# A change to a kernel

A Trainium2 kernel in Tile. Each change is traced through the code before it is run; then its result is given, and at the end why.

## The inputs

From the reference program:

~~~python
D_MODEL = 1024
BATCH = 1
SEQ = 512
DEPTH = 2
D_MIX = D_MODEL
CONV_W = D_MIX // 4
CONV_K = 31
POOL_W = D_MIX // 4
POOL_WINDOWS = (2, 4, 8, 16)
POOL_G = 4
POOL_GW = POOL_W // POOL_G
HEAD_DIM = 64
ATTN_W = D_MIX // 2
N_HEADS = ATTN_W // HEAD_DIM
IDX_HEADS = 4
IDX_DIM = 64
TOPK_MAX = 256
Q_BLOCK = 128
ROPE_THETA = 10000.0
PLE_DIM = 256
EPS = 1e-6
SPLITS = (CONV_W, CONV_W, CONV_W,
          POOL_W, POOL_W,
          ATTN_W, ATTN_W, ATTN_W, ATTN_W,
          IDX_HEADS * IDX_DIM, IDX_DIM, IDX_HEADS)
D_IN = 3 * CONV_W + 2 * POOL_W + 4 * ATTN_W + IDX_HEADS * IDX_DIM + IDX_DIM + IDX_HEADS
N_META = 16
H_A = 4
QK_NOPE = 128
QK_ROPE = 64
V_DIM = 128
Q_LORA = 256
KV_LORA = 128
H_B = 8
N_B = 64
RW = H_B * N_B
DECAY_LORA = 64
AAA_LORA = 64
GATE_LORA = 128
VRES_LORA = 32
RWKV_GN_EPS = 64e-5
MIX = H_A * V_DIM + RW
MLA_COLS = Q_LORA + KV_LORA + QK_ROPE
RWKV_COLS = 3 * RW + 2 * DECAY_LORA + 2 * AAA_LORA + GATE_LORA
IN_COLS = MLA_COLS + RWKV_COLS
def setup_inputs(seed=0):
    out = dict(first_inputs(seed))
    for name, value in second_inputs(seed + 1).items():
        if name != "x":
            out[name + "_2"] = value
    return out
def setup_inputs(seed=0):
    import zlib
    import numpy as np
    out = dict(_drawn_inputs(seed))
    spreads = {}
    factors = {'conv_dw_b': 4.052,
     'conv_ln_b': 8.0,
     'conv_pw_b': 4.11,
     'pool_b': 4.48,
     'mla_q_norm_2': 8.0,
     'mla_kv_norm_2': 4.697,
     'mla_out_norm_2': 6.317,
     'rwkv_w2_2': 4.129,
     'rwkv_k_k_2': 8.0,
     'rwkv_k_a_2': 4.715,
     'rwkv_gn_g_2': 8.0,
     'rwkv_gn_b_2': 8.0,
     'rwkv_v0_2': 3.174,
     'rwkv_v1_2': 2.749,
     'rwkv_v2_2': 2.78,
     'moe_b_group_2': 8.0,
     'moe_b_expert_2': 8.0}
    for name, (base, spread) in spreads.items():
        noise = np.random.default_rng([zlib.crc32(name.encode()), seed]).standard_normal(out[name].shape)
        drawn = base * np.exp(spread * noise) if base else spread * noise
        out[name] = __import__('jax').numpy.asarray(drawn.astype(out[name].dtype))
    for name, factor in factors.items():
        out[name] = (out[name] * factor).astype(out[name].dtype)
    return out
~~~

## The kernel

This version passes the check below. Parts that the changes do not touch are left out, as marked.

~~~python
import math
from contextlib import ExitStack
import numpy as np
import concourse.bass as bass
import concourse.tile as tile
from concourse import mybir
F32 = mybir.dt.float32
F32R = mybir.dt.float32r
I32 = mybir.dt.int32
AF = mybir.ActivationFunctionType
ALU = mybir.AluOpType
AX = mybir.AxisListType
PSUM = bass.MemoryType.PSUM
DRAM = bass.MemoryType.DRAM
D = 1024
S = 512
NM = 16
L2 = 528
HALF = 264
# ... lines 20 to 46 left out
ROWS = 576
TT = [(0, 16), (16, 128), (144, 128), (272, 128), (400, 128)]
# ... lines 49 to 51 left out
    for t, (t0, n) in enumerate(TT):
# ... lines 53 to 57 left out
def shape_constants2():
# ... lines 59 to 76 left out
    for lev in range(3, 6):
# ... lines 78 to 80 left out
        for d in range(2):
            T = low if (d == 0) == (lev < 5) else low.T
# ... lines 83 to 154 left out
class K:
    def __init__(self, tc, A, es):
        self.tc, self.nc, self.A = tc, tc.nc, A
        self.dr = es.enter_context(tc.tile_pool(name="dr", bufs=1, space=DRAM))
# ... lines 159 to 166 left out
    def t(self, tag, shape, bufs, dt=F32):
        self.n += 1
        return self.sb.tile(list(shape), dt, tag=tag, name=f"{tag}_{self.n}", bufs=bufs)
    def ps(self):
        self.n += 1
        return self.pp.tile([128, 512], F32, tag="ps", name=f"ps_{self.n}", bufs=self.nps)
# ... lines 173 to 175 left out
    def w8(self):
        return self.g_tile("w8", [128, 2304], self.NW)
# ... lines 178 to 181 left out
    def sm(self):
        return self.t("sm", [128, 8], 24)
# ... lines 184 to 201 left out
    def load_cols(self, w, c0, n, kt=8):
        t = self.w8()
        v = t[:, :kt * n].rearrange("p (k c) -> p k c", k=kt)
        self.nc.sync.dma_start(v, w[:, c0:c0 + n].rearrange("(k p) c -> p k c", p=128))
        return v
    def evac(self, out, ps, eng="v"):
# ... lines 208 to 256 left out
        ps = self.ps()
# ... lines 258 to 262 left out
        ps = self.ps()
# ... lines 264 to 277 left out
    def first_layer(self, l, h):
        nc, A = self.nc, self.A
# ... lines 280 to 290 left out
        def normed(t):
            nt = self.b4()
            nc.vector.scalar_tensor_tensor(nt, h[t], rs[:, t:t + 1], grow, op0=ALU.mult, op1=ALU.mult)
            return nt
# ... lines 295 to 298 left out
        ps = self.zT(wk, 0, nT, 68)
# ... lines 300 to 378 left out
        yT = [None] * 4 + [self.a() for _ in range(4)]
# ... lines 380 to 391 left out
        def dense():
# ... lines 393 to 410 left out
            for j in range(2):
# ... lines 412 to 426 left out
                for half in range(2):
                    r = slice(half * 64, half * 64 + 64)
                    sm = sums[(2, 4, 8, 16)[2 * j + half]]
# ... lines 430 to 462 left out
            cs = []
# ... lines 464 to 483 left out
        taps, fill = conv_taps(), dense()
        credit = 0.0
        for t in range(4):
            nk = (t + 1) * 128
            for hp in range(4):
                mx, nb, sm, rc = self.sm(), self.sm(), self.sm(), self.sm()
# ... lines 490 to 519 left out
                while credit > 0 and fill is not None:
                    c = next(fill, "end")
                    if c == "end":
                        fill = None
                    else:
                        credit -= c
        for _ in fill or ():
# ... lines 527 to 530 left out
        for j in (2, 3, 0, 1, 4, 5, 6, 7):
            nc.scalar.activation(yh[:, j], yT[j], AF.Copy)
            (nc.vector if j > 3 else nc.gpsimd).tensor_tensor(yl[:, j], yT[j], yh[:, j].bitcast(F32), op=ALU.subtract)
        for c in range(4):
            wt = self.split_cols(A["w_out"][l], c * 256, 256)
            cc = slice(c * 256, c * 256 + 256)
# ... lines 537 to 542 left out
        hT = self.transposed(lambda t: h[t])
# ... lines 544 to 546 left out
        for c in range(4):
            wt = self.split_cols(A["ple_gate_w"][l], c * 256, 256)
            for t in range(4):
                cc = slice(c * 256, c * 256 + 256)
# ... lines 551 to 553 left out
                for kk in range(8):
                    self.mm3(pg[:, :256], [x[:, kk, t * 128:(t + 1) * 128] for x in hT], [x[:, kk] for x in wt], kk == 0, kk == 7)
# ... lines 556 to 560 left out
    def psa(self, tag, bufs):
        self.n += 1
        return self.pp.tile([128, 512], F32, tag=tag, name=f"{tag}_{self.n}", bufs=bufs)
# ... lines 564 to 570 left out
    def first_block(self):
        nc = self.nc
        h = []
        for t in range(4):
            x = self.b4()
            nc.sync.dma_start(x, self.A["x"][t * 128:(t + 1) * 128])
            h.append(x)
        self.constants("const1", W1C, CONST1.shape[1])
        for l in range(2):
# ... lines 580 to 599 stand in the diff
        r = self.row_tile()
        self.nc.sync.dma_start(r[:, :n], src.to_broadcast([128, n]))
        return r
    def stats(self, q, x, n, st):
        nc = self.nc
        mean, sq, va, rs = [st[:n, i:i + 1] for i in range(2, 6)]
        nc.vector.tensor_scalar(mean, st[:n, 0:1], st[:n, 1:2], -1.0 / D, op0=ALU.add, op1=ALU.mult)
        nc.scalar.activation(q[:n], x[:n], AF.Square, bias=mean, accum_out=sq)
        nc.gpsimd.tensor_scalar(va, sq, 1.0 / D, 1e-5, op0=ALU.mult, op1=ALU.add)
        self.rsq(rs, va)
    def normed(self, q, x, n, st):
        self.nc.vector.tensor_scalar(q[:n], x[:n], st[:n, 2:3], st[:n, 5:6], op0=ALU.add, op1=ALU.mult)
    @staticmethod
    def staged(tiles, *stages):
        for i in range(len(tiles) + len(stages) - 1):
            for k, f in enumerate(stages):
                if 0 <= i - k < len(tiles):
                    f(tiles[i - k])
    def scaled(self, out, q, n, g, b, fast=False):
        nc = self.nc
        nc.vector.tensor_tensor(out[:n], q[:n], g[:n], op=ALU.mult)
# ... lines 621 to 627 stand in the diff
        hT, hs = self.hT_tiles(), self.rows_in_dram(0)
# ... lines 629 to 635 stand in the diff
            else:
                nc.sync.dma_start(x[:n], A["meta"])
                nc.scalar.activation(q[:n], x[:n], AF.Copy, accum_out=st[:n, 0:1])
            self.stats(q, x, n, st)
        def second(t):
            x, q, st = T[t]
            self.normed(q, x, TT[t][1], st)
            self.turned(q, t)
        def third(t):
            t0, n = TT[t]
            x, q, st = T[t]
            self.transposed2(hT, t)
            self.scaled(x, q, n, g, b)
            nc.sync.dma_start(hs[t0:t0 + n], x[:n])
        self.staged(range(5), first, second, third)
        return [hT[k // 2][:, k % 2] for k in range(8)], hs
    def rows_in_dram(self, j):
        return self.dr.tile([L2, D], F32, tag=f"hs{j}", name=f"hs{j}", bufs=1)
    def hT_tiles(self):
        return [self.gy() for _ in range(4)]
    def angles(self):
        nc = self.nc
        self.csd = self.dr.tile([2, 128, L2], F32, tag="csd", name="csd", bufs=1)
        pi = self.t("posi", [128, 512], 1, I32)
# ... lines 660 to 678 left out
        for j, x in enumerate((k, a)):
# ... lines 680 to 682 left out
    def turned(self, q, t):
        n = TT[t][1]
        self.tps[t] = [self.ps(), self.ps()]
        for i in range(8):
            self.nc.tensor.transpose(self.tps[t][i // 4][:, i % 4 * n:(i % 4 + 1) * n], q[:n, i * 128:(i + 1) * 128],
                                     self.c("ident")[:n, :n])
    def transposed2(self, hT, t):
        nc = self.nc
        t0, n = TT[t]
        for i in range(8):
            o, z = hT[i // 2][:, i % 2, t0:t0 + n], self.tps[t][i // 4][:, i % 4 * n:(i % 4 + 1) * n]
            if i % 2:
                nc.scalar.activation(o, z, AF.Identity, scale=self.pc("ng", i), bias=self.pc("nb", i))
            else:
                nc.vector.tensor_scalar(o, z, self.pc("ng", i), self.pc("nb", i), op0=ALU.mult, op1=ALU.add)
    def halves(self, lhs, rhs, m=128, start=True, stop=True, ps=None):
        ps = ps or [self.ps(), self.ps()]
        for k, (a, b) in enumerate(zip(lhs, rhs)):
# ... lines 701 to 704 left out
    def lnexp2(self, ps, scale, eps, out=None):
        nc = self.nc
        r = self.u()[:, :L2] if out is None else out
# ... lines 708 to 715 left out
    def proj_weights(self, l, tiles):
        wt = self.w8()[:, :2048].rearrange("p (j k c) -> p j k c", j=2, k=8)
        for j, i in enumerate(tiles):
            src = self.A["w_kpe"][l] if i == 3 else self.A["w_in_2"][l][:, (i * 128 if i < 3 else i * 128 - 64):][:, :128]
            self.nc.sync.dma_start(wt[:, j], src.rearrange("(k p) c -> p k c", p=128))
        return [wt[:, j] for j in range(len(tiles))]
    def proj_tile(self, w, hT):
        return self.halves([w[:, k] for k in range(8)], hT, ps=[self.sc(), self.sc()])
# ... lines 724 to 728 left out
    def shifted(self, i, w, hT):
        nc = self.nc
        ps = self.proj_tile(w, hT)
# ... lines 732 to 734 left out
        nc.vector.scalar_tensor_tensor(u[:, 1:], p[:, :-1], self.pc("mup", i), u[:, 1:], op0=ALU.mult, op1=ALU.add)
        nc.vector.scalar_tensor_tensor(u[:, :-1], p[:, 1:], self.pc("mun", i), u[:, :-1], op0=ALU.mult, op1=ALU.add)
# ... lines 737 to 743 stand in the diff
            for xs in ((i, 4 + i), (8 + i,)):
                if xs[0] in self.done:
                    continue
                ws = self.proj_weights(l, [4 + x for x in xs])
                for x, w in zip(xs, ws):
                    self.shifted(x, w, hT)
                    self.done.add(x)
                    yield 7.2
            if i == 1:
                for j in range(2):
                    ws = self.proj_weights(l, [2 * j, 2 * j + 1])
                    for x, w in enumerate(ws):
                        z = self.u()[:, :L2]
                        ps = self.proj_tile(w, hT)
                        self.both(z, ps)
                        nc.sync.dma_start(att[j, x], z)
# ... lines 760 to 766 stand in the diff
        w = self.u()[:, :L2]
        for x in range(2):
            xs = slice(x * HALF, (x + 1) * HALF)
            nc.vector.tensor_tensor(w[:, xs], ps[x][:, :HALF], sin[:, xs], op=ALU.mult)
        nc.gpsimd.tensor_tensor(o, z, cos, op=ALU.mult)
        nc.gpsimd.tensor_tensor(o, o, w, op=ALU.add)
    def rms_rows(self, tiles, gains, width):
        nc = self.nc
        sq = [self.u()[:, :L2] for _ in tiles]
# ... lines 776 to 780 left out
    def mla_inputs(self, l, att):
        nc, A = self.nc, self.A
# ... lines 783 to 786 left out
        for x, z in enumerate((cos, sin)):
# ... lines 788 to 791 left out
        yield 1.8
        self.rms_rows([ckv], [self.pc("kvn")], 128)
        yield 0.9
        wt = self.w8()
        uq = wt[:, :1536].rearrange("p (k c) -> p k c", k=2)
        nc.sync.dma_start(uq, A["w_uq"][l].rearrange("(k p) c -> p k c", p=128))
        self.qkd = self.dr.tile([4, 128, 2, L2], F32, tag="qkd", name=f"qkd_{l}", bufs=1)
        self.vd = self.dr.tile([L2, 512], F32, tag="vd", name=f"vd_{l}", bufs=1)
# ... lines 800 to 806 left out
        for j in range(2):
            z = up([uq[:, k, 512 + j * 128:640 + j * 128] for k in range(2)], cq, self.qpe[:, j])
            self.rope2(z, z, cos, sin)
            yield 3.0
# ... lines 811 to 820 left out
        for t, (t0, n) in enumerate(TT):
# ... lines 822 to 832 left out
    def mla(self, l, yd, last):
# ... lines 834 to 839 left out
        def scores(h, t):
            t0, n = TT[t]
# ... lines 842 to 849 left out
            sm, p = self.sm(), self.u()
# ... lines 851 to 862 left out
        def values(h, t, ps, o, p, dg):
            t0, n = TT[t]
# ... lines 865 to 883 left out
        for i, (h, t) in enumerate(units):
# ... lines 885 to 894 left out
            if i + 2 < len(units):
                ahead.append(scores(*units[i + 2]))
            values(h, t, *ahead.pop(0))
            yield 3.9
            if t < 4:
                continue
# ... lines 901 to 904 left out
            nc.sync.dma_start(yd[h], out)
            yield 1.0
# ... lines 907 to 921 left out
    def residual_values(self, l):
        nc, A = self.nc, self.A
        v1 = self.u()[:, :128].rearrange("p (k c) -> p k c", k=4)
        nc.sync.dma_start(v1, A["rwkv_v1"][l - 1].rearrange("(k p) c -> p k c", p=128))
        vl = self.big()
        self.v2, self.vlow = vl[:32, :512], vl[:32, 512:512 + L2]
        nc.sync.dma_start(self.v2, A["rwkv_v2"][l - 1])
        ps = [self.ps(), self.ps()]
        for i in range(4):
            vv = self.u()[:, :L2]
            nc.sync.dma_start(vv, self.rw[8 + i])
# ... lines 933 to 939 stand in the diff
        mup, mun = [self.pv2[:, P2[k]:P2[k] + 15] for k in ("mup", "mun")]
        nc.vector.tensor_tensor(self.mu0, mup, mun, op=ALU.add)
        nc.vector.tensor_scalar(self.mu0, self.mu0, -1.0, 1.0, op0=ALU.mult, op1=ALU.add)
        if l == 0:
            self.vfirst = self.dr.tile([4, 128, L2], F32, tag="vfirst", name="vfirst", bufs=1)
        first = (12, 0, 4, 8, 13, 14) if l == 0 else (12, 0, 4, 13, 8, 9, 10, 11, 14)
        low = [None] * 3
        self.side = self.dr.tile([5, 128, L2], F32, tag="side", name=f"side_{l}", bufs=1)
        self.done = set()
        for j in range(0, len(first), 2):
            for i, w in zip(first[j:j + 2], self.proj_weights(l, [4 + x for x in first[j:j + 2]])):
                u = self.shifted(i, w, hT)
# ... lines 952 to 959 left out
                    nc.sync.dma_start(self.side[4], u)
        self.v2 = self.vlow = None
# ... lines 962 to 971 stand in the diff
            while fill is not None and (n > 0 or all(x == "end" for x in state)):
                c = next(fill, "end")
                if c is None:
                    break
                if c == "end":
                    fill = None
                else:
                    n -= c
            for i, g in enumerate(pairs):
                if state[i] == "end":
                    continue
                if i and not self.RULES[state[i]](state[i - 1], state[i - 2] if i > 1 else "end"):
                    continue
                while not {i, 4 + i, 8 + i} <= self.done:
# ... lines 986 to 992 stand in the diff
             "invert": lambda a, b: a in ("double", "chain", "end") and b in ("chain", "end"),
             "double": lambda a, b: a in ("chain", "end") and b == "end",
             "chain": lambda a, b: True}
    PS = (4, 0)
    RATE = 3.8
    def rwkv_pair(self, l, i, low, v2, vlow, yd):
        nc, A = self.nc, self.A
        cs = slice(i * 128, (i + 1) * 128)
# ... lines 1001 to 1003 left out
        for j, k in enumerate(("rwkv_w2", "rwkv_a2")):
            for d in range(2):
                nc.sync.dma_start(wl[d * 64:d * 64 + 64, j, d], A[k][l][d * 64:d * 64 + 64, cs])
        rk = self.big()[:, :2 * L2].rearrange("p (j t) -> p j t", j=2)
        nc.sync.dma_start(rk, self.rw[i:i + 5:4].rearrange("j p t -> p j t"))
        R, Kk = rk[:, 0], rk[:, 1]
        vk = self.big()
# ... lines 1011 to 1016 left out
        else:
            vf, t = self.u()[:, :L2], self.u()[:, :L2]
            nc.sync.dma_start(vf, self.vfirst[i])
            ps = self.halves([v2[:, cs]], [vlow[:32]])
# ... lines 1021 to 1031 left out
        yield "go"
# ... lines 1033 to 1041 left out
        for d in range(2):
            x = self.big().rearrange("p (s n) -> p s n", s=2)
            kr.append(x)
            lw, P = x[:, 0], x[:, 1]
# ... lines 1046 to 1087 left out
        ps = self.halves([self.c("ones64")], [bonus])
        for x in range(2):
            xs = slice(x * HALF, (x + 1) * HALF)
# ... lines 1091 to 1094 left out
        ps, p8 = self.ps(), self.ps()
# ... lines 1096 to 1111 left out
        D, E = [self.t(x, [128, 2, 9, 8], 2) for x in ("d8", "e8")]
# ... lines 1113 to 1152 left out
        T, Sx = self.big(), self.big()
# ... lines 1154 to 1199 left out
        def products(g, left, right):
            ps = self.ps()
            for b in self.blocks(g):
                q, _, o = self.place(*b)
# ... lines 1204 to 1245 left out
        pc, py = self.ps(), self.ps()
# ... lines 1247 to 1249 left out
        for s in range(9):
# ... lines 1251 to 1253 left out
            with self.tc.high_priority(offset=self.AHEAD):
# ... lines 1255 to 1292 left out
                else:
                    nc.scalar.activation(UV[qs, s].rearrange("p d n -> p (d n)"), pu[qs, :256], AF.Copy, scale=-1.0)
                    for d, hh in four:
                        hs = slice(hh * 64, hh * 64 + 64)
                        nc.tensor.matmul(pH[hs, d * 64:d * 64 + 64], BT[d][:, s, hs], UV[:, s, d, hs], start=True, stop=True)
                    for hh in range(2):
                        hs = slice(hh * 64, hh * 64 + 64)
                        nc.vector.tensor_tensor(Hn[hs, :, hs], Hn[hs, :, hs], pH[hs].rearrange("p (d n) -> p d n", d=2), op=ALU.add)
            for hh in range(2):
                hs = slice(hh * 64, hh * 64 + 64)
                for d in range(2):
                    c = cc[d]
                    if c:
                        mm = [(UV[:, s, d, hs], GC[d][:, hh, s])]
                        if s:
                            mm.append((H[:, d, hs], kr[d][:, 1, c * 64:c * 64 + 64]))
                        for a, b in mm:
                            nc.tensor.matmul(py[hs, (c - 1) * 64:c * 64], a, b, start=s == 0, stop=s == 8 and b is mm[-1][1])
                if s == 8:
                    mm = [(UV[:, 0, 0, hs], GC[0][:, hh, 0, 48:]), (UV[:, 8, 1, hs], GC[1][:, hh, 8, 48:]),
                          (H[:, 1, hs], kr[1][:, 1, 48:64])]
                    for j, (a, b) in enumerate(mm):
                        nc.tensor.matmul(p0[hs], a, b, start=j == 0, stop=j == 2)
            if s < 8:
                H = Hn
                yield
# ... lines 1319 to 1321 left out
        yield
        ps = self.halves([self.c("ones64")], [y])
# ... lines 1324 to 1335 left out
        nc.sync.dma_start(wg, A["rwkv_g2"][l][:, cs])
        ps = self.halves([wg], [gate])
        out = self.y67()[:, 1] if i == 3 else y
        for x in range(2):
            xs = slice(x * HALF, (x + 1) * HALF)
            nc.vector.tensor_tensor(out[:, xs], ps[x][:, :HALF], y[:, xs], op=ALU.mult)
# ... lines 1342 to 1404 stand in the diff
        nc.sync.dma_start(br[:36, 0:1], A["moe_br"][l].rearrange("(c o) -> c o", o=1))
        g, b = self.row(A["ln1_g"][l:l + 1]), self.row(A["ln1_b"][l:l + 1])
        gain = self.pv2[:, P2["n1g"]:P2["n1g"] + 8]
        nc.gpsimd.tensor_tensor(wg, wr, gain[:, :, None].to_broadcast([128, 8, 36]), op=ALU.mult)
# ... lines 1409 to 1431 stand in the diff
            n = TT[t][1]
            q, st = T[t]
            self.normed(h[t], h[t], n, st)
# ... lines 1435 to 1439 left out
            self.turned(h[t], t)
        def third(t):
            t0, n = TT[t]
            hT = self.t("hTr", [128, 8, 128], 2)
            for g4 in range(2):
                self.evac(hT[:, 4 * g4:4 * g4 + 4, :n], self.tps[t][g4][:, :4 * n].rearrange("p (k c) -> p k c", k=4), "va"[g4])
            ps = self.ps()
            for k in range(8):
                nc.tensor.matmul(ps[:36, :n], wg[:, k], hT[:, k, :n], start=k == 0, stop=k == 7)
            lT = self.t("lgT", [36, 128], 2)
            nc.scalar.activation(lT[:, :n], ps[:36, :n], AF.Identity, bias=br[:36, 1:2])
            T[t] = ps, lT
        def fourth(t):
            n = TT[t][1]
            ps, lT = T[t]
            nc.tensor.transpose(ps[:n, 256:292], lT[:, :n], self.c("ident")[:36, :36])
            nc.vector.tensor_copy(lg[:n, t], ps[:n, 256:292])
# ... lines 1457 to 1463 stand in the diff
        return h, hd, lg
    def next_params(self, l):
        nc = self.nc
        self.pv2 = self.g_tile("pv2", [128, N_P2], 2)
        self.ph2 = self.g_tile("ph2", [128, N_P2], 2)
# ... lines 1469 to 1472 left out
    def moe(self, l, h, hd, lg, tiles, out=None):
        nc, tc, A = self.nc, self.tc, self.A
        zd = self.dr.tile([2 * L2, D], F32, tag="zd", name=f"zd_{l}", bufs=1)
# ... lines 1476 to 1492 left out
        nc.vector.tensor_reduce(gm, lg[:, :, :4], axis=AX.X, op=ALU.max)
        nc.vector.tensor_tensor(eq, lg[:, :, :4], bc(gm, 4), op=ALU.is_equal)
        gi = first_of(eq, io8, 4, "gi")
        nc.vector.tensor_tensor(ge, lg[:, :, :4], bc(gm, 4), op=ALU.subtract)
# ... lines 1497 to 1500 left out
        for t in range(5):
            nc.vector.tensor_tensor(el4[:, t], lg[:, t, 4:].rearrange("p (g e) -> p g e", g=4),
# ... lines 1503 to 1517 left out
        gt = self.t("gate", [128, 2, 5], 1)
# ... lines 1519 to 1540 left out
        T = slice(tiles[0], 5)
# ... lines 1542 to 1548 left out
        for k in range(2):
            nc.vector.tensor_tensor(ohr[:, k, T], OH[:, k, T], rank[:, T], op=ALU.mult)
        nc.vector.tensor_reduce(pf[:, :, T], ohr[:, :, T], axis=AX.X, op=ALU.add)
        for k in range(2):
            nc.vector.tensor_tensor(rk[:, k, T], self.c("iota64")[:, None].to_broadcast([128, nt, 64]),
                                    pf[:, k, T, None].to_broadcast([128, nt, 64]), op=ALU.is_equal)
        ps = self.ps()[:, :32].rearrange("p (c j) -> p c j", c=2)
        all_ = [(t, k) for t in tiles for k in range(2)]
        for q in range(2):
            for t, k in all_:
                n = TT[t][1]
                nc.tensor.matmul(ps[q * 64:q * 64 + 64], rk[:n, k, t], what[:n, k, t, :, q::2],
                                 start=(t, k) == all_[0], stop=(t, k) == all_[-1])
        idx = self.t("idx", [128, 16, 2], 1, I32)
        nc.vector.tensor_scalar(idx.rearrange("p j c -> p c j"), ps, float(NOROW), None, op0=ALU.add)
        for t in tiles:
            nc.scalar.activation(h[t][:TT[t][1]], h[t][:TT[t][1]], AF.Copy, scale=self.ALPHA)
        prev = []
        for j in range(16):
            x = self.rows()
            nc.vector.memset(x, 0.0)
            nc.gpsimd.indirect_dma_start(out=x, out_offset=None, in_=hd[:, :],
                                         in_offset=bass.IndirectOffsetOnAxis(ap=idx[:, j, 0:1], axis=0),
                                         bounds_check=L2 - 1, oob_is_err=False)
            xT = self.t("hTr", [128, 8, 128], 2)
            self.turn(xT, x)
            while len(self.weights) < 6 * j + 6:
                self.weights.append(self.load_w(*self.expert_weights(l)[len(self.weights)]))
            w1, w3, w2 = [self.weights[6 * j + 2 * k:6 * j + 2 * k + 2] for k in range(3)]
            y = self.expert_pair(xT, w1, w3, w2)
            ins = nc.gpsimd.indirect_dma_start(out=zd[:, :], out_offset=bass.IndirectOffsetOnAxis(ap=idx[:, j, 1:2], axis=0),
                                               in_=y, in_offset=None, bounds_check=2 * L2 - 1, oob_is_err=False)
            for p in prev:
                tc.declare_no_dep(ins.ins, p.ins, reason="other rows")
# ... lines 1583 to 1614 stand in the diff
        nc, tc, A = self.nc, self.tc, self.A
        ps = self.ps()
        for i, t in enumerate(tiles):
            m = TT[t][1]
            nc.tensor.matmul(ps[:, :32], self.c("ones")[:m], oh[:m, t], start=i == 0, stop=i == len(tiles) - 1)
        cnt, nb, pre = [self.t(x, [128, 32], 1) for x in ("cnt", "nb", "pre")]
        nc.vector.tensor_copy(cnt, ps[:, :32])
        nc.vector.tensor_scalar(nb, cnt, float(self.CAP), None, op0=ALU.is_gt)
        for th in range(self.CAP + 128, L2, 128):
            nc.vector.scalar_tensor_tensor(nb, cnt, float(th), nb, op0=ALU.is_gt, op1=ALU.add)
        nc.vector.tensor_tensor_scan(pre, self.c("ones")[:, :32], nb, 0.0, op0=ALU.mult, op1=ALU.add)
        more = self.t("more", [128, 4], 1)
        done = cnt
        nc.vector.tensor_scalar(done, pre, self.c("iotap"), None, op0=ALU.is_le)
        nc.vector.tensor_reduce(more[:, 0:1], done, axis=AX.X, op=ALU.add)
        nc.vector.tensor_copy(more[:, 3:4], pre[:, 31:32])
        nc.vector.tensor_tensor(done, done, pre, op=ALU.mult)
        nc.vector.tensor_reduce(more[:, 1:2], done, axis=AX.X, op=ALU.max)
        nc.vector.tensor_tensor(more[:, 1:2], self.c("iotap"), more[:, 1:2], op=ALU.subtract)
        nc.vector.tensor_scalar(more[:, 1:2], more[:, 1:2], 128.0, float(self.CAP), op0=ALU.mult, op1=ALU.add)
        nc.vector.tensor_copy(more[:, 2:3], more[:, 0:1])
        mi = self.t("morei", [128, 4], 1, I32)
        nc.vector.tensor_copy(mi, more)
        lst = self.dr.tile([self.EXTRA, 4], I32, tag="lst", name=f"lst_{l}", bufs=1)
        nc.sync.dma_start(lst, mi[:self.EXTRA])
        n = nc.values_load(mi[0:1, 3:4], min_val=0, max_val=self.EXTRA)
# ... lines 1641 to 1647 stand in the diff
            nc.sync.dma_start(codes, A["codes"])
            place = self.t("place", [128, 2, 5], 1, I32)
            T = slice(tiles[0], 5)
            for k in range(2):
                pl, ex = self.sm()[:, :5], self.sm()[:, :5]
                nc.vector.tensor_tensor(OH[:, k], OH[:, k], self.c("iota32")[:, None].to_broadcast([128, 5, 32]), op=ALU.mult)
                nc.vector.tensor_reduce(ex, OH[:, k], axis=AX.X, op=ALU.add)
                nc.vector.scalar_tensor_tensor(pl[:, T], pf[:, k, T], 32.0, ex[:, T], op0=ALU.mult, op1=ALU.add)
                nc.vector.tensor_copy(place[:, k, T], pl[:, T])
            prev = []
            for t in tiles:
                m = TT[t][1]
                for k in range(2):
# ... lines 1661 to 1665 left out
                    prev.append(ins)
            with tc.For_i(0, n, 1) as i:
                ent = self.t("ent", [1, 4], 1, I32)
                nc.sync.dma_start(ent, lst[bass.ds(i, 1)])
                e, r0, pe = [nc.values_load(ent[0:1, k:k + 1], min_val=0, max_val=m)
                             for k, m in ((0, 31), (1, ROWS - 128), (2, 31))]
                ix = self.t("ix", [128, 2], 1, I32)
# ... lines 1673 to 1675 left out
                nc.gpsimd.indirect_dma_start(out=x, out_offset=None, in_=hd[:, :],
                                             in_offset=bass.IndirectOffsetOnAxis(ap=ix[:, 0:1], axis=0),
                                             bounds_check=L2 - 1, oob_is_err=False)
                xT = self.t("hTr", [128, 8, 128], 2)
# ... lines 1680 to 1686 stand in the diff
                for ps, ww in ((p1, w[0]), (p3, w[1])):
                    for k in range(8):
                        nc.tensor.matmul(ps[:, :256], xT[:, k], ww[:, k], start=k == 0, stop=k == 7)
                aT = self.gated(p1, p3)
                y = self.t("my", [128, 1024], 2)
                for h in range(2):
                    ps = self.ps()
                    for k in range(2):
                        nc.tensor.matmul(ps, aT[:, k], w[2][:, k, h * 512:h * 512 + 512], start=k == 0, stop=k == 1)
                    self.evac(y[:, h * 512:h * 512 + 512], ps, "va"[h])
                nc.gpsimd.indirect_dma_start(out=zd[:, :], out_offset=bass.IndirectOffsetOnAxis(ap=ix[:, 1:2], axis=0),
                                             in_=y, in_offset=None, bounds_check=2 * L2 - 1, oob_is_err=False)
    def gated(self, p1, p3):
        nc = self.nc
        a = self.t("mh", [128, 256], 2)
# ... lines 1702 to 1704 left out
        ps = self.ps()
        for k in range(2):
            nc.tensor.transpose(ps[:, k * 128:(k + 1) * 128], a[:, k * 128:(k + 1) * 128], self.c("ident"))
        aT = self.t("mhT", [128, 2, 128], 2)
        self.evac(aT, ps[:, :256].rearrange("p (k c) -> p k c", k=2), "a")
        return aT
    def turn(self, xT, x):
        for g in range(2):
            ps = self.ps()
            for k in range(4):
                self.nc.tensor.transpose(ps[:, k * 128:(k + 1) * 128], x[:, (4 * g + k) * 128:(4 * g + k + 1) * 128],
# ... lines 1716 to 1740 stand in the diff
        for n in range(2):
# ... lines 1742 to 1748 stand in the diff
def host_arrays(x):
    a = {"const1": CONST1, "const2": CONST2}
# ... lines 1751 to 1771 left out
    a["w_in_2"], a["w_out_2"] = w, x["w_out_2"]
# ... lines 1773 to 1775 left out
def program(tc, A, out):
    nc = tc.nc
    with ExitStack() as es:
        k = K(tc, A, es)
        with ExitStack() as e1:
            k.pool(e1, "b1", 3, 0)
            h1 = k.first_block()
            fin = k.dr.tile([S, D], F32, tag="fin", name="fin", bufs=1)
            for t in range(4):
                nc.sync.dma_start(fin[t * 128:(t + 1) * 128], h1[t])
        k.g2 = es.enter_context(tc.tile_pool(name="g2", bufs=1))
        k.constants("const2", W2C, CONST2.shape[1])
        with ExitStack() as e2:
            k.pool(e2, "b2", 8, 0)
            h1 = []
            for t in range(4):
                x = k.b4()
                nc.sync.dma_start(x, fin[t * 128:(t + 1) * 128])
                h1.append(x)
            k.next_params(0)
            hT, hs = k.embed(h1)
            k.angles()
        for l in range(2):
            last = l == 1
            tiles = list(range(1 if last else 0, 5))
            with ExitStack() as e2:
# ... lines 1802 to 1812 stand in the diff
def kernel(**inputs):
    import concourse.bacc as bacc
    from concourse.bass_utils import run_bass_kernel_spmd
    arrays = host_arrays({k: np.asarray(v) for k, v in inputs.items()})
    nc = bacc.Bacc("TRN2", target_bir_lowering=False, num_devices=1)
    A, given = {}, {}
    for name, a in arrays.items():
        A[name] = nc.dram_tensor(f"in_{name}_dram", a.shape, mybir.dt.from_np(a.dtype), kind="ExternalInput").ap()
        given[f"in_{name}_dram"] = a
    out = nc.dram_tensor("out_0_dram", (S, D), F32, kind="ExternalOutput").ap()
# ... lines 1823 to 1825 left out
    return r.results[0]["out_0_dram"].reshape(1, S, D)
~~~

## The check

Each version is built for the chip and then run in the instruction-level simulator with its race detector on. The run must end, and the outputs must be finite and agree with the reference within bounds. A version can fail by a data race, a semaphore race, a deadlock, NaN or inf, wrong values, a read of memory that it has not written, or a refusal by the build. The simulator fills memory that was never written with NaN and refuses most reads of bytes that still belong to an earlier tile. Tile gives a tile its slot at its first write; tiles of one tag take their slots in the order in which the code first writes them, while other ready work may be reordered; a deadlock over slots is found when the kernel is built.

## Change 1, to the kernel above

~~~diff
--- before.py
+++ after.py
@@ -580,20 +580,20 @@
             h = self.first_layer(l, h)
         return h
     NW = 3
-    NU, NBIG = (12, 12), 21
-    nu = 11
+    NU, NBIG = (10, 10), 22
+    nu = 3
     AHEAD = 300
     def u(self):
         return self.t("u", [128, 576], self.nu)
     def big(self):
-        return self.t("big", [128, 1152], self.NBIG)
+        return self.g_tile("big", [128, 1152], self.NBIG)
     def gy(self):
         return self.g_tile("gy", [128, 2, L2], 4)
     def g_tile(self, tag, shape, bufs, dt=F32):
         self.n += 1
         return self.g2.tile(list(shape), dt, tag=tag, name=f"{tag}_{self.n}", bufs=bufs)
-    def h_tile(self):
-        return self.t("h", [128, 1024], 5)
+    def wide(self):
+        return self.big()[:, :D]
     def row_tile(self):
         return self.t("row", [128, 1024], 2)
     def row(self, src, n=1024):
@@ -621,7 +621,7 @@
         (nc.vector if fast else nc.gpsimd).tensor_tensor(out[:n], out[:n], b[:n], op=ALU.add)
     def embed(self, h1):
         nc, A = self.nc, self.A
-        fg = self.t("fg", [128, D], 1)
+        fg = self.wide()
         nc.sync.dma_start(fg, A["final_norm_g"].to_broadcast([128, D]))
         rs = self.rms_rstd(h1, 1e-6)
         g, b = self.row(A["emb_g"]), self.row(A["emb_b"])
@@ -629,7 +629,7 @@
         T = {}
         def first(t):
             t0, n = TT[t]
-            x, q, st = T[t] = self.t("h", [128, 1024], 4), self.t("q", [128, 1024], 4), self.sm()
+            x, q, st = T[t] = self.wide(), self.wide(), self.sm()
             nc.vector.memset(st[:, :2], 0.0)
             if t:
                 nc.vector.scalar_tensor_tensor(x, h1[t - 1], rs[:, t - 1:t], fg, op0=ALU.mult, op1=ALU.mult, accum_out=st[:, 0:1])
@@ -737,7 +737,7 @@
         if i < 12:
             nc.sync.dma_start(self.rw[i], u)
         return u
-    def fill(self, l, hT, hs, yd, od, tiles):
+    def fill(self, l, hT, hs, yd, tiles):
         nc = self.nc
         att = self.dr.tile([2, 2, 128, L2], F32, tag="att", name=f"att_{l}", bufs=1)
         for i in range(1, 4):
@@ -760,7 +760,7 @@
                         yield 7.2
         yield from self.mla_inputs(l, att)
         yield from self.mla(l, yd, 0 not in tiles)
-        yield from self.out_parts(l, hs, yd, od, tiles)
+        yield from self.out_parts(l, hs, yd, tiles)
     def rope2(self, z, o, cos, sin):
         nc = self.nc
         ps = self.halves([self.c("swap")], [z])
@@ -933,7 +933,7 @@
             self.halves([v1[:, i]], [vv], m=32, ps=ps, start=i == 0, stop=i == 3)
         for x in range(2):
             nc.vector.tensor_copy(self.vlow[:, x * HALF:(x + 1) * HALF], ps[x][:32, :HALF])
-    def mixers(self, l, hT, hs, yd, od, tiles):
+    def mixers(self, l, hT, hs, yd, tiles):
         nc = self.nc
         self.rw = self.dr.tile([12, 128, L2], F32, tag="rw", name=f"rw_{l}", bufs=1)
         self.mu0 = self.t("mu0", [128, 15], 1)
@@ -962,10 +962,9 @@
         if l:
             self.residual_values(l)
         pairs = [self.rwkv_pair(l, i, low, self.v2, self.vlow, yd) for i in range(4)]
-        fill = self.fill(l, hT, hs, yd, od, tiles)
-        self.ended = 0
+        fill = self.fill(l, hT, hs, yd, tiles)
         self.last2 = None
-        state = ["wait"] * 4
+        state = self.state = ["wait"] * 4
         n = 0.0
         while fill is not None or any(x != "end" for x in state):
             n += self.RATE
@@ -986,7 +985,6 @@
                     n -= next(fill)
                 r = next(g, "end")
                 state[i] = r or ("go" if state[i] == "wait" else state[i])
-            self.ended = next((i for i, x in enumerate(state) if x != "end"), 4)
     ORDER = ("wait", "go", "invert", "double", "chain", "end")
     RULES = {"wait": lambda a, b: a in ("invert", "double", "chain", "end") and b in ("chain", "end"),
              "go": lambda a, b: True,
@@ -1342,63 +1340,47 @@
         if i < 3:
             nc.sync.dma_start(yd[4 + i], out)
     ALPHA = 4.0 ** 0.25
-    MORE = 1
-    def out_parts(self, l, hs, yd, od, tiles):
-        nc = self.nc
-        while self.ended < 3:
+    EARLY = 8
+    def out_parts(self, l, hs, yd, tiles):
+        nc = self.nc
+        while self.state[:3] != ["end"] * 3 or self.state[3] not in ("chain", "end"):
             yield None
         y = [self.gy() for _ in range(3)] + [self.y67()]
         self.yT = [y[j // 2][:, j % 2] for j in range(8)]
         for j in range(7):
             nc.sync.dma_start(self.yT[j], yd[j])
-        self.wo = [self.load_cols(self.A["w_out_2"][l], c * 256, 256) for c in range(2)]
-        wo = [[w[:, k] for k in range(8)] for w in self.wo]
-        for c in range(2, 4):
+        wo = self.wo = []
+        for c in range(4):
+            if c < 2:
+                w = self.load_cols(self.A["w_out_2"][l], c * 256, 256)
+                wo.append([w[:, k] for k in range(8)])
+                continue
             wo.append([])
             for x in range(2):
-                v = self.big()[:, :1024].rearrange("p (k c) -> p k c", k=4)
+                v = self.wide().rearrange("p (k c) -> p k c", k=4)
                 nc.sync.dma_start(v, self.A["w_out_2"][l][x * 512:x * 512 + 512, c * 256:c * 256 + 256]
                                   .rearrange("(k p) c -> p k c", p=128))
                 wo[c] += [v[:, k] for k in range(4)]
-        self.parts = []
-        more = self.MORE
+        self.h = [None] * 5
         for t in tiles:
-            if self.ended == 4:
-                more -= 1
-                if more < 0:
-                    break
             t0, n = TT[t]
+            h = self.h[t] = self.wide()
+            nc.sync.dma_start(h[:n], hs[t0:t0 + n])
             for c in range(4):
-                x = self.u()[:, :256]
-                nc.sync.dma_start(x[:n], hs[t0:t0 + n, c * 256:c * 256 + 256])
-                ps = self.ps()
+                ps, cs = self.ps(), slice(c * 256, c * 256 + 256)
                 for k in range(7):
                     nc.tensor.matmul(ps[:n, :256], self.yT[k][:, t0:t0 + n], wo[c][k], start=k == 0, stop=k == 6)
-                nc.vector.scalar_tensor_tensor(x[:n], x[:n], self.ALPHA, ps[:n, :256], op0=ALU.mult, op1=ALU.add)
-                nc.sync.dma_start(od[t0:t0 + n, c * 256:c * 256 + 256], x[:n])
+                nc.vector.scalar_tensor_tensor(h[:n, cs], h[:n, cs], self.ALPHA, ps[:n, :256], op0=ALU.mult, op1=ALU.add)
                 yield 3.1
-            self.parts.append(t)
+        self.nw = 0
+        self.weights = [self.load_w(*x) for x in self.expert_weights(l)[:self.EARLY]]
     def y67(self):
         if self.last2 is None:
             self.last2 = self.gy()
         return self.last2
-    def out_rest(self, l, hs, yd, od, tiles):
+    def out_rest(self, l, tiles):
         nc, A = self.nc, self.A
-        h = [self.h_tile() if t in tiles else None for t in range(5)]
-        w7 = [self.t("mh", [128, 256], 2) for _ in range(2)]
-        for c in range(2):
-            nc.sync.dma_start(w7[c], A["w_out_2"][l][896:, 512 + c * 256:768 + c * 256])
-        wo = [[w[:, k] for k in range(8)] for w in self.wo]
-        if len(self.parts) < len(tiles):
-            for c in range(2, 4):
-                w = self.t("w8m", [128, 2048], self.W8M)[:, :1792].rearrange("p (k c) -> p k c", k=7)
-                nc.sync.dma_start(w, A["w_out_2"][l][:896, c * 256:c * 256 + 256].rearrange("(k p) c -> p k c", p=128))
-                wo.append([w[:, k] for k in range(7)] + [w7[c - 2]])
-        else:
-            wo += [[w7[c - 2]] * 8 for c in range(2, 4)]
-        for t in tiles:
-            t0, n = TT[t]
-            nc.sync.dma_start(h[t][:n], (od if t in self.parts else hs)[t0:t0 + n])
+        h, wo = self.h, self.wo
         wr, wg = self.t("wr", [128, 8, 36], 1), self.t("wrg", [128, 8, 36], 1)
         nc.sync.dma_start(wr, A["moe_wr"][l].rearrange("(k p) c -> p k c", p=128))
         br = self.t("br", [128, 2], 1)
@@ -1409,23 +1391,19 @@
         lg = self.t("lg", [128, 5, 36], 1)
         nc.gpsimd.memset(lg, 0.0)
         hd = self.dr.tile([L2, D], F32, tag="hd", name=f"hd_{l}", bufs=1)
-        self.nw = 2
-        self.weights = [self.load_w(*x) for x in self.expert_weights(l)[:self.W8M + 3]]
         P, T = {}, {}
         def part(t):
             t0, n = TT[t]
             P[t] = [self.ps(), self.ps()]
-            ks = range(7 if t in self.parts else 0, 8)
             for c in range(4):
-                for k in ks:
-                    nc.tensor.matmul(P[t][c // 2][:n, c % 2 * 256:c % 2 * 256 + 256], self.yT[k][:, t0:t0 + n], wo[c][k],
-                                     start=k == ks[0], stop=k == 7)
+                nc.tensor.matmul(P[t][c // 2][:n, c % 2 * 256:c % 2 * 256 + 256], self.yT[7][:, t0:t0 + n], wo[c][7],
+                                 start=True, stop=True)
         def first(t):
             n = TT[t][1]
             T[t] = q, st = self.t("my", [128, 1024], 2), self.sm()
             for x in range(2):
                 xs = slice(x * 512, x * 512 + 512)
-                nc.vector.scalar_tensor_tensor(h[t][:n, xs], h[t][:n, xs], 1.0 if t in self.parts else self.ALPHA, P[t][x][:n],
+                nc.vector.scalar_tensor_tensor(h[t][:n, xs], h[t][:n, xs], 1.0, P[t][x][:n],
                                                op0=ALU.mult, op1=ALU.add, accum_out=st[:n, x:x + 1])
             self.stats(q, h[t], n, st)
         def second(t):
@@ -1457,7 +1435,7 @@
         def fifth(t):
             t0, n = TT[t]
             self.scaled(h[t], h[t], n, g, b)
-            nc.gpsimd.dma_start(hd[t0:t0 + n], h[t][:n])
+            nc.sync.dma_start(hd[t0:t0 + n], h[t][:n])
         self.staged(tiles, part, first, second, third, fourth, fifth)
         if tiles[0]:
             nc.sync.dma_start(hd[:NM], h[1][:NM])
@@ -1583,32 +1561,34 @@
             prev.append(ins)
         self.overflow(l, oh, OH, pf, hd, zd, tiles)
         g, b = self.row(A["ln2_g"][l:l + 1]), self.row(A["ln2_b"][l:l + 1])
-        zv = zd.rearrange("(t k) d -> t (k d)", k=2)
+        zv = zd.rearrange("(t k) d -> t k d", k=2)
         if out is None:
             hT, hs = self.hT_tiles(), self.rows_in_dram(1)
             self.next_params(l + 1)
         T = {}
         def first(t):
             t0, n = TT[t]
-            T[t] = z, st = self.t("w8m", [128, 2048], self.W8M), self.sm()
-            nc.sync.dma_start(z[:n], zv[t0:t0 + n])
+            T[t] = z, st = [self.wide() for _ in range(2)], self.sm()
             nc.vector.memset(st[:, :2], 0.0)
             for k in range(2):
-                nc.vector.scalar_tensor_tensor(h[t][:n], z[:n, k * D:(k + 1) * D], gt[:n, k, t:t + 1], h[t][:n],
+                nc.sync.dma_start(z[k][:n], zv[t0:t0 + n, k])
+                nc.vector.scalar_tensor_tensor(h[t][:n], z[k][:n], gt[:n, k, t:t + 1], h[t][:n],
                                                op0=ALU.mult, op1=ALU.add, **(dict(accum_out=st[:n, 0:1]) if k else {}))
-            self.stats(z[:, :D], h[t], n, st)
+            self.stats(z[0], h[t], n, st)
         def second(t):
             z, st = T[t]
-            self.normed(z[:, :D], h[t], TT[t][1], st)
+            self.normed(h[t], h[t], TT[t][1], st)
             if out is None:
-                self.turned(z[:, :D], t)
+                self.turned(h[t], t)
         def third(t):
             t0, n = TT[t]
             if out is None:
                 self.transposed2(hT, t)
-            self.scaled(h[t], T[t][0][:, :D], n, g, b, t == 4)
+        def fourth(t):
+            t0, n = TT[t]
+            self.scaled(h[t], h[t], n, g, b, t == 4 and out is not None)
             nc.sync.dma_start(hs[t0:t0 + n] if out is None else out[t0 - NM:t0 - NM + n], h[t][:n])
-        self.staged(tiles, first, second, third)
+        self.staged(tiles, first, second, third, fourth)
         if out is None:
             return [hT[k // 2][:, k % 2] for k in range(8)], hs
     def overflow(self, l, oh, OH, pf, hd, zd, tiles):
@@ -1641,7 +1621,7 @@
         tab = self.dr.tile([ROWS * 32, 2], I32, tag="tab", name=f"tab_{l}", bufs=1)
         tv = tab.rearrange("(r c) two -> c r two", c=32)
         with tc.If(n > 0):
-            none = self.t("w8m", [128, 2048], self.W8M)[:, :ROWS // 2].bitcast(I32)
+            none = self.w8()[:, :ROWS // 2].bitcast(I32)
             nc.vector.memset(none, NOROW)
             nc.sync.dma_start(tab.rearrange("(p c) two -> p (c two)", p=128), none)
             codes = self.t("codes", [128, 20], 1, I32)
@@ -1680,7 +1660,7 @@
                 self.turn(xT, x)
                 w = []
                 for k, kt in (("moe_w1", 8), ("moe_w3", 8), ("moe_w2", 2)):
-                    t = self.t("w8m", [128, 2048], self.W8M).rearrange("p (k c) -> p k c", k=kt)
+                    t = self.w8()[:, :2048].rearrange("p (k c) -> p k c", k=kt)
                     nc.sync.dma_start(t, A[k][l, bass.ds(e, 1)].rearrange("o (k p) c -> p (o k) c", p=128))
                     w.append(t)
                 p1, p3 = self.ps(), self.ps()
@@ -1716,25 +1696,33 @@
                                          self.c("ident"))
             self.evac(xT[:, 4 * g:4 * g + 4], ps.rearrange("p (k c) -> p k c", k=4), "va"[g])
     nw = 0
-    W8M = 11
+    W8M = 1
     def rows(self):
         return self.gy().rearrange("p a b -> p (a b)")[:, :1024]
     def expert_weights(self, l):
         return [(self.A[k][l, 2 * j + q], kt) for j in range(16) for k, kt in (("moe_w1", 8), ("moe_w3", 8), ("moe_w2", 2))
                 for q in range(2)]
     def load_w(self, src, kt):
+        nb = self.NBIG // 2 - 3
+        i = self.nw % (nb + self.W8M + 3)
         self.nw += 1
-        t = self.w8()[:, :2048] if self.nw % (self.W8M + 3) < 3 else self.t("w8m", [128, 2048], self.W8M)
+        if i < nb:
+            h = kt // 2
+            v = [self.wide().rearrange("p (k c) -> p k c", k=h) for _ in range(2)]
+            for x in range(2):
+                self.nc.sync.dma_start(v[x], src[x * 128 * h:(x + 1) * 128 * h].rearrange("(k p) c -> p k c", p=128))
+            return [v[k // h][:, k % h] for k in range(kt)]
+        t = self.t("w8m", [128, 2048], self.W8M) if i < nb + self.W8M else self.w8()[:, :2048]
         v = t.rearrange("p (k c) -> p k c", k=kt)
         self.nc.sync.dma_start(v, src.rearrange("(k p) c -> p k c", p=128))
-        return v
+        return [v[:, k] for k in range(kt)]
     def expert_pair(self, xT, w1, w3, w2):
         nc = self.nc
         p1, p3 = self.ps(), self.ps()
         for k in range(8):
             for ps, w in ((p1, w1), (p3, w3)):
                 for q in range(2):
-                    nc.tensor.matmul(ps[q * 64:q * 64 + 64, :256], xT[:, k, q * 64:q * 64 + 64], w[q][:, k],
+                    nc.tensor.matmul(ps[q * 64:q * 64 + 64, :256], xT[:, k, q * 64:q * 64 + 64], w[q][k],
                                      start=k == 0, stop=k == 7)
         aT = self.gated(p1, p3)
         y = self.t("my", [128, 1024], 2)
@@ -1742,7 +1730,7 @@
             ps = self.ps()
             for k in range(2):
                 for q in range(2):
-                    nc.tensor.matmul(ps[q * 64:q * 64 + 64], aT[:, k, q * 64:q * 64 + 64], w2[q][:, k, n * 512:n * 512 + 512],
+                    nc.tensor.matmul(ps[q * 64:q * 64 + 64], aT[:, k, q * 64:q * 64 + 64], w2[q][k][:, n * 512:n * 512 + 512],
                                      start=k == 0, stop=k == 1)
             self.evac(y[:, n * 512:n * 512 + 512], ps, "va"[n])
         return y
@@ -1802,11 +1790,10 @@
                 k.pool(e2, f"a{l}", *k.PS)
                 k.nu = k.NU[l]
                 yd = k.dr.tile([8, 128, L2], F32, tag="yd", name=f"yd_{l}", bufs=1)
-                od = k.dr.tile([L2, D], F32, tag="od", name=f"od_{l}", bufs=1)
-                k.mixers(l, hT, hs, yd, od, tiles)
+                k.mixers(l, hT, hs, yd, tiles)
             with ExitStack() as e2:
                 k.pool(e2, f"m{l}", 8, 0)
-                h, hd, lg = k.out_rest(l, hs, yd, od, tiles)
+                h, hd, lg = k.out_rest(l, tiles)
                 r = k.moe(l, h, hd, lg, tiles, out if last else None)
                 if not last:
                     hT, hs = r
~~~

### Trace

**Step 1. Hunks in order.**
- Constants: `NU` 12 to 10, `NBIG` 21 to 22, default `nu` 11 to 3. Tag `big` moves to the outer pool `g2`; `wide()` is 1024 columns of a `big`.
- `embed`: `fg`, `x`, `q` become wides.
- `fill`, `mixers`: `od` goes away; `self.ended` is replaced by `self.state`.
- `out_parts`: new start condition, `h` kept in SBUF, all tiles processed, eight expert weights loaded early.
- `out_rest`: only k=7 products remain; the `hd` store moves to the sync queue.
- `moe`: two wides for z, in-place `normed`, a fourth stage.
- `overflow`: `w8m` becomes `w8`.
- `load_w`, `expert_pair`: a rotation of 12, halves, lists of k slices.
- `program`: calls match.

**Step 2. Space.** In the mixers the old bytes are 21·4608 + 12·2304 = 124416. The new are 22·4608 + 10·2304 = 101376 + 23040 = 124416, so the sum is equal. In the expert phase the old `h` and `w8m` take 5·4096 + 11·8192 = 110592; the new take 101376 + 8192 = 109568, a shrinkage. In `embed` the old 9·4096 + 11·2304 = 62208 becomes 101376 + 6912 = 108288, about 45 KiB more. The printed g2 tags are 101376 + 3·9216 + 4·4224 = 145920; constants and `b4` counts are left out, so this total cannot be formed. Against the 208 KiB usable that the Trainium skill's SBUF page gives, about 65 KiB remains for those and for rows. No overflow is shown.

**Step 3. Embed slots.** The wides are one `fg` and 2·5 for x and q: 11 of 22. Does anything read beyond n rows? At t=0, `x[:n]` with n=16 is loaded, and `stats`, `normed` and `turned` all slice `[:n]`. For t≥1 n is 128 and x is written whole. `nu` = 3 serves `angles`, whose lines 660 to 678 are left out; the number of `u` tiles live there cannot be counted. This remains a residual risk.

**Step 4. Start condition.** `state = self.state = [...]` is one list, mutated by `state[i] = ...`, so `out_parts` sees updates. It waits with `yield None` until pairs 0 to 2 are "end" and pair 3 is "chain" or "end". Can the None reach `n -= next(fill)`? That loop runs only while `{i, 4+i, 8+i}` is not in `done`. `fill` adds those for i=1..3 before it enters `out_parts`, so no. When all states are "end" the condition holds and the generator proceeds. The stores yd[4..6] are emitted before pair 2's "end", hence before the loads of `yd[j]` for j<7, and Tile orders them through the DRAM tile.

**Step 5. Slots of `big` at the early loads.** For l=0: wo halves 4, h 5, and eight weights. nb = 22//2−3 = 8, so i = 0..7 all go to wides: 16. The sum is 25 against 22. Is this a deadlock? The x=0 halves hold k 0..3 and are last read in the `out_parts` products, so two are released there. Then 2+5+16 = 23: the last weight's second half waits for one wo half. That half is released after `part(t)` reads `wo[c][7]` for every t. `part` needs `yT[7]`, written by pair 3 after its chain, and PSUM. It needs no later weight.

A cycle would need pair 3 to first-write a `big` after the early loads in code order. The visible bigs, `rk`, `vk`, the two `kr`, `T` and `Sx`, are all created before the loop over s, and the wait for "chain" puts them before `out_parts`. In the printed tail, `out` is `y67` or `y`. The source of `wg` in lines 1324 to 1335 is left out. No visible line closes a cycle.

Pair 3's own live bigs are freed when its chain and tail finish, and these do not depend on the wides that wait. For l=1, h takes 4: 2+4+16 = 22, which fits.

**Step 6. The gy slots.** `hT` holds four gy tiles. Its last readers are the projections in `fill`, before `out_parts`. Then three gy plus `y67` make four. Pair 3 writes `y67()[:, 1]`; `yT[6]` is loaded into `[:, 0]`. Whichever comes first, `last2` yields the same tile, and the halves are disjoint. `rows()` in the experts waits for `part`, which does not need it.

**Step 7. Products and residual.** `out_parts` sums k=0..6 with start at k=0, stop at 6, in 256 columns, and writes ALPHA·h + ps into `h[:n, cs]`. `part` writes `P[t][c//2]`, two regions per bank, each a single start=True product. The second start clears the bank's written-bits, but not the data, and nothing accumulates afterwards, so the first region survives. `wo[c]` has eight entries for c<2 and 4+4 for c≥2; index 7 is rows 896..1023 in both. `first` adds P with factor 1.0. The value is ALPHA·h + all eight products, as required. Every t in `tiles` has h, t=0 being absent for l=1 in both places.

**Step 8. Weight rotation.** The period is 8+1+3 = 12, two expert pairs. Trip j=0 uses weights 0..5. Trip j=1 needs 6,7 (wides), 8 (`w8m`, one slot), 9..11 (`w8`, three slots; wo[0] and wo[1] are released by `part`). Trip j=2 loads 12 → i=0, into wides freed by j=0. Trip j=15 loads 90..95, i = 6..11. Expert wides 16 plus h 5 are 21 of 22. At no trip do live weights exceed a tag's slots: one `w8m` and three `w8` in odd trips only.

Shapes: kt=8 gives h=4, `src[x*512:...]`, [128,4,256], 1024 columns. kt=2 gives h=1, rows x·128, [128,1,1024]. `v[k // h][:, k % h]` is a two-dimensional slice; `w[q][k]` and `w2[q][k][:, n*512:...]` match. The early weights lie in `g2`, so closing pool `a0` does not remove them.

**Step 9. Overflow.** `none` is 288 columns of `w8`; tab has 576·32·2/128 = 288 words per partition. The loop takes three `w8` with three slots, all consumed by the products in the same trip. Earlier weights and `none` are released by then.

**Step 10. Final stages.** The z wides are each loaded on `[:n]` from `zv[t0:t0+n, k]`, row 2t+k as before. `stats` overwrites z[0] after its reader, a tracked hazard. `normed(h, h)` is elementwise at the same addresses, so the 2-port partial-overlap hazard does not arise. `turned` reads h; `scaled` in `fourth` writes it two stages later, and the dependency holds it back. `transposed2` applies gain and bias to the normalised value. The wides are 2 per tile with 17 slots free of h.

**Step 11. `hd` store.** The sync DMA writes the DRAM tile and the gathers read it through the pool queue. The DMA page says two DMAs need a completion wait; Tile inserts it from the tile's accesses. The only declared no-dep is between scatters.

**Step 12. Weighing.** No printed line fails. The riskiest access is the second half of early weight 7 in a full `big` tag. It closes through `part`, whose `wo[c][7]` reads release slots without needing any weight, and through the wait for `"chain"`. The remainder is a slot deadlock or lack of space in unseen lines. The forecast is a pass.

Verdict before the run: it passes the check (chance of passing: 77 in 100).

### Result

The version passed the check.

## Why change 1 passed

A near version produced NaN or inf:

~~~text
NonfiniteError: yd_0_6963 has 67584 nan elements, 100%
~~~

From that version to this one:

~~~diff
--- before.py
+++ after.py
@@ -1344,5 +1344,5 @@
     def out_parts(self, l, hs, yd, tiles):
         nc = self.nc
-        while self.state[3] not in ("chain", "end"):
+        while self.state[:3] != ["end"] * 3 or self.state[3] not in ("chain", "end"):
             yield None
         y = [self.gy() for _ in range(3)] + [self.y67()]
~~~

The easiest place to break was the new start condition of `out_parts`, which replaces `while self.ended < 3`. After it come the loads `nc.sync.dma_start(self.yT[j], yd[j])` for j = 0 to 6. Pairs 0 to 2 write yd[4] to yd[6] with `nc.sync.dma_start(yd[4 + i], out)`, near the end of their generators. If the load is written earlier in the code than the store, there is no write for it to depend on.

The near version waited only for `self.state[3]` to reach "chain". `RULES["double"]` lets pair 3 step on to "chain" once pair 1 is "end" and pair 2 is merely in "chain" or "end". So pair 2 may still owe its store.

The message gives 67584 NaN elements, 100%, in yd_0. 128·528 = 67584 is exactly one [128, L2] slab, so likely yd[6]; the message names no index.

`self.state[:3] != ["end"] * 3` prevents this: a state becomes "end" only when `next(g, "end")` finds the generator finished, its store included. `state = self.state = ["wait"] * 4` keeps both names on one list. The old `self.ended < 3` gave the same protection. That code order decides the dependency is inferred from the code and the message; neither states it.

On a chip. No chip run of this version is shown, and a pass in the simulator leaves that open.

The trace in hindsight. Step 4 decided it: it required "end" for pairs 0 to 2 and placed the yd[4..6] stores before the loads. Step 2 is incomplete: its "printed g2 tags" leave out `pv2` and `ph2`, which `next_params` also takes with `g_tile`, two slots each, so less than the stated 65 KiB remained. The sums hold as sums: 124416 bytes on both sides, 109568, 108288, 145920, 2+5+16 = 23, period 12, 288 words. Step 12 ranked the full `big` tag as riskiest, whereas the near run broke at the condition of Step 4. Steps 2, 3 and 5 rested on left-out lines; the pass settles their doubts on space, the `u` count in `angles` and a build-time slot deadlock. Step 11's "only declared no-dep" could not be checked against the omitted lines of `overflow`.

To carry over. When a start condition for interleaved generators is rewritten, list each DRAM slab that is read after it and check that the condition implies that every producer's store is already emitted, using the scheduling rules to find a producer still in progress.
